# A change to a kernel

A Trainium2 kernel in Tile. Each change is traced through the code before it is run; then its result is given, and at the end why.

## The inputs

From the reference program:

~~~python
D_MODEL = 1024
BATCH = 1
SEQ = 1024
DEPTH = 2
A_HEADS = 4
A_DK = 128
A_DV = 128
A_KD = A_HEADS * A_DK
A_WIDTH = A_HEADS * A_DV
A_CHUNK = 64
B_Q_HEADS = 8
B_KV_HEADS = 2
B_HEAD_DIM = 64
B_WIDTH = B_Q_HEADS * B_HEAD_DIM
B_KV_WIDTH = B_KV_HEADS * B_HEAD_DIM
WINDOW = 128
ROPE_DIM = B_HEAD_DIM // 4
ROPE_THETA = 500000.0
AB_IN_WIDTH = 2 * A_KD + 2 * A_WIDTH + B_WIDTH + 2 * B_KV_WIDTH
AB_OUT_WIDTH = A_WIDTH + B_WIDTH
POOL_WINDOWS = (2, 4, 8, 16)
POOL_GROUPS = 4
POOL_GROUP = D_MODEL // POOL_GROUPS
D_FF = 2816
CONV_WIDTH = 3
N_EVEN = (DEPTH + 1) // 2
N_ODD = DEPTH // 2
ALPHA = (2.0 * DEPTH) ** 0.25
BETA = (8.0 * DEPTH) ** -0.25
LN_EPS = 1e-5
RMS_EPS = 1e-6
kernel_name = "hybrid_hgrn2_swa_pool_convffn_deepnorm"
F32 = jnp.float32
_drawn_inputs = setup_inputs
def setup_inputs(seed: int = 0) -> dict:
    key = jax.random.key(seed)
    ks = jax.random.split(key, 20)
    n = jax.random.normal
    D = D_MODEL
    x = n(ks[0], (BATCH, SEQ, D), F32)
    c = n(ks[1], (BATCH, D), F32)
    offs = jax.random.randint(ks[2], (BATCH, 1), 0, 4096, dtype=jnp.int32)
    positions = offs + jnp.arange(SEQ, dtype=jnp.int32)[None, :]
    ada_w = n(ks[3], (DEPTH, D, 6 * D), F32) * D ** -0.5
    ada_b = 0.02 * n(ks[4], (DEPTH, 6 * D), F32)
    ln_g = 1.0 + 0.02 * n(ks[5], (DEPTH, 2, D), F32)
    ln_b = 0.02 * n(ks[6], (DEPTH, 2, D), F32)
    ab_w_in = n(ks[7], (N_EVEN, D, AB_IN_WIDTH), F32) * D ** -0.5
    ab_w_out = n(ks[8], (N_EVEN, AB_OUT_WIDTH, D), F32) * (AB_OUT_WIDTH ** -0.5 * BETA)
    hgrn_lb_raw = 0.5 * n(ks[9], (N_EVEN, A_KD), F32)
    hgrn_norm_g = 1.0 + 0.02 * n(ks[10], (N_EVEN, A_DV), F32)
    attn_sinks = 0.5 * n(ks[11], (N_EVEN, B_Q_HEADS), F32)
    pool_w = n(ks[12], (N_ODD, POOL_GROUPS, POOL_GROUP, POOL_GROUP), F32) * (POOL_GROUP ** -0.5 * BETA)
    pool_scale = 1.0 + 0.02 * n(ks[13], (N_ODD, D), F32)
    ffn_w_up = n(ks[14], (DEPTH, D, 2 * D_FF), F32) * D ** -0.5
    ffn_conv_w = n(ks[15], (DEPTH, CONV_WIDTH, D_FF), F32) * CONV_WIDTH ** -0.5
    ffn_conv_b = 0.02 * n(ks[16], (DEPTH, D_FF), F32)
    ffn_w_down = n(ks[17], (DEPTH, D_FF, D), F32) * (D_FF ** -0.5 * BETA)
    return {"x": x, "c": c, "positions": positions, "ada_w": ada_w, "ada_b": ada_b,
            "ln_g": ln_g, "ln_b": ln_b, "ab_w_in": ab_w_in, "ab_w_out": ab_w_out,
            "hgrn_lb_raw": hgrn_lb_raw, "hgrn_norm_g": hgrn_norm_g, "attn_sinks": attn_sinks,
            "pool_w": pool_w, "pool_scale": pool_scale, "ffn_w_up": ffn_w_up,
            "ffn_conv_w": ffn_conv_w, "ffn_conv_b": ffn_conv_b, "ffn_w_down": ffn_w_down}
def setup_inputs(seed=0):
    import zlib
    import numpy as np
    out = dict(_drawn_inputs(seed))
    spreads = {}
    factors = {'ada_b': 2.831,
     'hgrn_norm_g': 25.859,
     'attn_sinks': 34.689,
     'pool_scale': 23.691,
     'ffn_conv_b': 8.0}
    for name, (base, spread) in spreads.items():
        noise = np.random.default_rng([zlib.crc32(name.encode()), seed]).standard_normal(out[name].shape)
        drawn = base * np.exp(spread * noise) if base else spread * noise
        out[name] = __import__('jax').numpy.asarray(drawn.astype(out[name].dtype))
    for name, factor in factors.items():
        out[name] = (out[name] * factor).astype(out[name].dtype)
    return out
~~~

## The kernel

This version passes the check below. Parts that the changes do not touch are left out, as marked.

~~~python
from contextlib import ExitStack
import numpy as np
import concourse.bass as bass
import concourse.tile as tile
from concourse import mybir
from concourse._compat import with_exitstack
F32 = mybir.dt.float32
F32R = mybir.dt.float32r
I32 = mybir.dt.int32
U8 = mybir.dt.uint8
AF = mybir.ActivationFunctionType
ALU = mybir.AluOpType
PSUM = bass.MemoryType.PSUM
P = 128
D = 1024
T = 1024
NH = 2
HT = T // NH
NT = HT // P
KT = D // P
FF = 2816
FT = FF // P
CHUNKS = ((0, 8), (8, 8), (16, 6))
HK = KT // 2
FP = FT // 2
DEPTH = 2
ALPHA = (2.0 * DEPTH) ** 0.25
LN_EPS = 1e-5
RMS_EPS = 1e-6
LEVELS = (1, 2, 4, 8, 16, 32, 64)
NEG = -1.0e30
TWO_PI = 2.0 * np.pi
INV_2PI = float(np.float32(1.0 / TWO_PI))
MAGIC = 12582912.0
C1 = 6.28125
C2 = float(np.float32(np.float16(TWO_PI - C1)))
C3 = float(np.float32(TWO_PI - C1 - C2))
PI_F = 3.1415925
T2_BUFS = 25
B4_BUFS = 10
A4_BUFS = 16
R_SWA = 1
R_HEAD = 0.9
R_NP = 3
WS_BUFS = 4
WH_BUFS = 4
AHEAD = 2
KEEP = 5
PIN = 1
EARLY = (16, 22)
EARLY_CONV = (0, 12)
FILL = 0.65
HEADS_Q = (0, 4, 1, 5, 2, 6, 3, 7)
@with_exitstack
def trunk(ctx: ExitStack, tc: tile.TileContext, a: dict, out: bass.AP):
    nc = tc.nc
    V, S, PE = nc.vector, nc.scalar, nc.tensor
    cp = ctx.enter_context(tc.tile_pool(name="cp", bufs=1))
    wp = ctx.enter_context(tc.tile_pool(name="wp", bufs=1))
    hp = ctx.enter_context(tc.tile_pool(name="hp", bufs=A4_BUFS))
    dp = ctx.enter_context(tc.tile_pool(name="dp", bufs=1, space=bass.MemoryType.DRAM))
    tp = ctx.enter_context(tc.tile_pool(name="tp", bufs=1))
    sp = ctx.enter_context(tc.tile_pool(name="sp", bufs=1))
    pm = ctx.enter_context(tc.tile_pool(name="pm", bufs=4, space=PSUM))
    pa = ctx.enter_context(tc.tile_pool(name="pa", bufs=4, space=PSUM))
    def t2(name, w=HT):
        return tp.tile([P, HT + 16], F32, tag="t2", name=name, bufs=T2_BUFS)[:, :w]
    def b4(name):
        return tp.tile([P, 1024], F32, tag="b4", name=name, bufs=B4_BUFS)
    def sm(shape, name, bufs=4, dt=F32):
        return sp.tile(shape, dt, tag=name, name=name, bufs=bufs)
    def mm(name):
        return pm.tile([P, 512], F32, tag="mm", name=name)
    def ax(name):
        return pa.tile([P, 512], F32, tag="ax", name=name)
    def col(t, i):
        return t[:, i : i + 1]
    active = []
    def start(gen, rate):
        active.append([gen, rate, 0])
        return gen
    def tick():
        for item in list(active):
            item[2] += item[1]
            while item[2] >= 1:
                item[2] -= 1
                with ExitStack() as order:
                    for i in behind:
                        order.enter_context(tc.issue_after(i.ins))
                    over = next(item[0], active) is active
                if over:
                    active.remove(item)
                    break
    def finish(gen=None, keep=0):
        if gen is not None:
            for _ in gen:
                pass
            active[:] = [x for x in active if x[0] is not gen]
        else:
            while len(active) > keep:
                for _ in active.pop(0)[0]:
                    pass
    def load(name, shape, dt=F32, src=None):
        t = cp.tile(shape, dt, tag=name, name=name)
        nc.sync.dma_start(t, a[name] if src is None else src)
        return t
    cb = load("c", [P, D], src=a["c"].broadcast_to([P, D]))
    S.activation(cb, cb, AF.Silu)
    adab = load("ada_bT", [P, 96])
    mean_f = t2("mean_f", P)
    V.memset(mean_f, 1.0 / D)
    mean_w = cp.tile([P, P], F32R, tag="mean_w", name="mean_w")
    S.copy(mean_w, mean_f)
    mean_c = mean_w[:, 0:1].bitcast(F32)
    mods = {
        (l, ch): cp.tile([P, KT], F32, tag=f"mod{l}{ch}", name=f"mod{l}{ch}")
        for l in range(DEPTH)
        for ch in range(6)
    }
    done = set()
    def ada_tile(l, ch, k):
        w = wp.tile([P, 1024], F32, tag="ws", name="adast", bufs=WS_BUFS)
        nc.sync.dma_start(w, a["ada_wT"][l, ch * KT + k])
        V.tensor_tensor_reduce(
            out=w, in0=w, in1=cb, scale=1.0, scalar=0.0, op0=ALU.mult, op1=ALU.add,
            accum_out=col(mods[l, ch], k),
        )
    def ada_bias(l, ch, k0=0, k1=KT):
        m = mods[l, ch][:, k0:k1]
        c0 = l * 48 + ch * KT
        V.tensor_tensor(m, m, adab[:, c0 + k0 : c0 + k1], ALU.add)
    def ada_iter():
        for l, ch in ((0, 2), (0, 4), (0, 3), (0, 5), (1, 1), (1, 0), (1, 2), (1, 4), (1, 3), (1, 5)):
            for k in range(KT):
                ada_tile(l, ch, k)
                if k == KT - 1:
                    ada_bias(l, ch)
                    done.add((l, ch))
                yield
    filler = ada_iter()
    pace = [FILL, 0]
    def fill():
        pace[1] += pace[0]
        while pace[1] >= 1:
            pace[1] -= 1
            next(filler, None)
    def need(*keys):
        while not all(k in done for k in keys):
            next(filler)
    def wgran(src, n=1024, hl=None):
        st = wp.tile([P, 1024], F32, tag="ws", name="wst", bufs=WS_BUFS)
        nc.sync.dma_start(st[:, :n], src)
        return parts(st, n, hl)
    def again(src, key, n, hl):
        if hl is None:
            t = wp.tile([P, 2, 1024], F32R, tag="wh", name="whl", bufs=WH_BUFS)
            hl = (t[:, 0, :], t[:, 1, :])
        nc.sync.dma_start(hl[1][:, :n].bitcast(F32), wlo[key])
        st = wp.tile([P, 1024], F32, tag="ws", name="wst", bufs=WS_BUFS)
        nc.sync.dma_start(st[:, :n], src)
        S.copy(hl[0][:, :n], st[:, :n])
        return hl
    wlo = {}
    def parts(st, n=1024, hl=None):
        if hl is None:
            t = wp.tile([P, 2, 1024], F32R, tag="wh", name="whl", bufs=WH_BUFS)
            hl = (t[:, 0, :], t[:, 1, :])
        made[:] = split(hl[0][:, :n], hl[1][:, :n], st[:, :n])
        return hl
    made = []
    behind = []
    worder = []
    for hf in range(NH):
        if hf:
            worder += [("w_tok", g, i) for i in range(2) for g in range(3)]
        for hd in range(4):
            if hf or hd:
                worder += [("w_feat", 2 * hd), ("w_feat", 2 * hd + 1)]
            worder += [("w_tok", 3 + hd, 0), ("w_tok", 3 + hd, 1)]
    for hf in range(NH):
        worder += [("w_out", j) for j in range(KT)]
    for l in range(DEPTH):
        worder += [("w_up", l, i) for i in range(EARLY[l])]
        worder += [("late", l, i) for i in range(EARLY[l])]
        worder += [("pair", l, i) for i in range(EARLY[l], FT)]
        for hf in range(NH):
            final = (l, hf) == (DEPTH - 1, NH - 1)
            for g in range(KT // 2):
                for c0, n in CHUNKS[:2] if final else CHUNKS:
                    worder += [("w_dn", l, hf, j, c0, n) for j in (2 * g, 2 * g + 1)]
            if final:
                worder += [("w_dn", l, hf, j, *CHUNKS[2]) for j in range(KT)]
    fetched = []
    splits = {}
    def stage(src):
        st = wp.tile([P, 1024], F32, tag="ws", name="wst", bufs=WS_BUFS)
        nc.sync.dma_start(st, src)
        return st
    def pair_weights(l, i, whole):
        wa, wb = stage(a["w_up"][l, i]), stage(a["w_up"][l, FT + i])
        a11, a12, a21, a22 = wa[:, :512], wa[:, 512:], wb[:, :512], wb[:, 512:]
        ga = parts(wa) if whole else None
        f = wp.tile([P, 1024], F32, tag="ws", name="wsum", bufs=WS_BUFS)
        V.tensor_tensor(f[:, :512], a21, a22, ALU.add)
        V.tensor_tensor(f[:, 512:], f[:, :512], a11, ALU.subtract)
        s4 = t2("s4")
        V.tensor_tensor(s4, a12, f[:, 512:], ALU.subtract)
        V.tensor_tensor(a21, a11, a21, ALU.subtract)
        gf = parts(f)
# ... lines 210 to 212 left out
        half = lambda g, i: tuple(x[:, i * 512 : (i + 1) * 512] for x in g)
        g = {"s1": half(gf, 0), "s2": half(gf, 1), "s3": half(gb, 0), "a22": half(gb, 1), "s4": gs}
        if whole:
            g |= {"a11": half(ga, 0), "a12": half(ga, 1)}
# ... lines 217 to 239 left out
    def weight(*key, ahead=AHEAD):
        while len(fetched) < ahead + 1 and worder:
            fetch()
        k, w = fetched.pop(0)
        assert k == key, (k, key)
        return w
    def split(hi, lo, src):
        return S.copy(hi, src), V.tensor_tensor(lo, src, hi.bitcast(F32), ALU.subtract)
    PASSES = ((0, 0), (0, 1), (1, 0))
    def gemm(ps, w, act, nk):
        n = nk * len(PASSES)
        i = 0
        for k in range(nk):
            for wi, hi in PASSES:
                PE.matmul(ps, w[wi][:, k * P : (k + 1) * P], act(k, hi), start=i == 0, stop=i == n - 1)
                i += 1
            if k == (nk + 2) // 3 - 1 or k == (2 * nk + 2) // 3 - 1:
                tick()
        fill()
    def rsqrt(v, n, name):
        y = sm([P, NT], name + "y")[:, :n]
        t = sm([P, NT], name + "t")[:, :n]
        V.tensor_scalar(y.bitcast(I32), v.bitcast(I32), 1, None, ALU.logical_shift_right)
        V.tensor_scalar(y.bitcast(I32), y.bitcast(I32), -1.0, float(0x5F3759DF), ALU.mult, ALU.add)
        for _ in range(3):
            V.scalar_tensor_tensor(t, y, -0.5, y, ALU.mult, ALU.mult)
            V.tensor_tensor(t, t, v, ALU.mult)
            V.scalar_tensor_tensor(y, t, 1.5, y, ALU.add, ALU.mult)
        return y
    def layer_norm(r, w=HT, s=None):
        if s is None:
            s = t2("lns")[:, :w]
            V.tensor_tensor(s, r[0], r[1], ALU.add)
# ... lines 273 to 276 left out
        mu = ax("mu")[:, :w]
        if w < HT:
            PE.matmul(mu, mean_w.bitcast(F32), s, start=True, stop=True)
        else:
# ... lines 281 to 313 left out
    def ln_vecs(i, l, sc, sh):
        g, b = lng[:, i * KT : (i + 1) * KT], lnb[:, i * KT : (i + 1) * KT]
        q = [cp.tile([P, KT], F32, tag=f"v{i}{z}", name=f"v{i}{z}") for z in range(4)]
        o = cp.tile([P, KT], F32, tag=f"v{i}o", name=f"v{i}o")
        V.tensor_scalar(o, mods[l, sc], 1.0, None, ALU.add)
        V.tensor_tensor(q[0], g, o, ALU.mult)
        V.tensor_tensor(q[1], b, o, ALU.mult)
        V.tensor_tensor(q[1], q[1], mods[l, sh], ALU.add)
        V.tensor_scalar(q[2], g, ALPHA, None, ALU.mult)
        V.tensor_scalar(q[3], b, ALPHA, None, ALU.mult)
        return q
    def modulate(n, j, sv, tv, hl, act=False, keep=None):
        hf = t2("hf")
        S.activation(hl[j][:, 0, :], n, AF.Identity, bias=col(tv, j), scale=col(sv, j))
        if act:
            S.activation(hf, n, AF.Identity, bias=col(tv, j), scale=col(sv, j))
        else:
            V.tensor_scalar(hf, n, col(sv, j), col(tv, j), ALU.mult, ALU.add)
        V.tensor_tensor(hl[j][:, 1, :], hf, hl[j][:, 0, :].bitcast(F32), ALU.subtract)
        if keep is not None:
            (nc.scalar if act else nc.sync).dma_start(keep, hf)
    def a4(name):
        return hp.tile([P, 1024], F32R, tag="a4", name=name)
    def two(t):
        return t.rearrange("p (two t) -> p two t", two=2)
    def hl8(name):
        return [two(a4(f"{name}_{j}")) for j in range(KT)]
    s0 = cp.tile([P, KT], F32, tag="s0", name="s0")
    t0 = mods[0, 0]
    h0 = [hl8("h0_0"), None]
    def load_h0(hf):
        for k in range(KT):
            x = t2("x0")
            nc.sync.dma_start(x, a["xT"][hf, k])
            modulate(x, k, s0, t0, h0[hf])
            yield
    def first_h0():
        for k in range(KT):
            for ch in (1, 0):
                ada_tile(0, ch, k)
                ada_bias(0, ch, k, k + 1)
            V.tensor_scalar(col(s0, k), col(mods[0, 1], k), 1.0, None, ALU.add)
            x = t2("x0")
            nc.sync.dma_start(x, a["xT"][0, k])
            modulate(x, k, s0, t0, h0[0], act=k > 0)
            yield
    def tok_products(ps, w, h, k, t, first, last):
        for pi, (wi, hi) in enumerate(PASSES):
            PE.matmul(
                ps[t // 2][:, (t % 2) * 256 : (t % 2 + 1) * 256],
                h[k][:, hi, t * P : (t + 1) * P],
                w[wi][:, (k % 4) * 256 : (k % 4 + 1) * 256],
                start=first and pi == 0 and t % 2 == 0,
                stop=last and pi == 2 and t % 2 == 1,
            )
    def swa_tiles(hf):
        z = [b4(f"z{g}_{hf}").rearrange("p (t c) -> p t c", t=NT) for g in range(3)]
        ps = [[mm("zt"), mm("zt")], [mm("zt"), ax("zt")], [ax("zt"), ax("zt")]]
        return z, ps
    def swa_copy(z, ps):
        for g in (0, 2, 1):
            for t in range(0, NT, 2):
                put = V.tensor_copy if t else S.copy
                put(z[g][:, t : t + 2, :], ps[g][t // 2].rearrange("p (t c) -> p t c", t=2))
# ... lines 378 to 392 left out
    def first_in():
        h = h0[0]
        z, ps = swa_tiles(0)
        pf = [mm("af"), ax("aq")]
        more = [(a4("w0"), a4("w0")) for i in range(4)]
        feed = first_h0()
# ... lines 399 to 426 left out
    def head_in(hd, hf, pf=None):
        h = h0[hf]
        act = lambda k, hi: h[k][:, hi, :]
        if pf is None:
            ps = mm("af")
            gemm(ps, weight("w_feat", 2 * hd), act, KT)
        else:
# ... lines 434 to 439 left out
        tick()
        if pf is None:
            ps = mm("aq")
            gemm(ps, weight("w_feat", 2 * hd + 1), act, KT)
        else:
# ... lines 445 to 451 left out
        for t in range(0, NT, 2):
            ps = mm("zt")
            for u in range(2):
                i = 0
# ... lines 456 to 478 left out
    icnt = cp.tile([P, 4, 16], F32, tag="icnt", name="icnt")
    nc.sync.dma_start(icnt, a["icnt"].broadcast_to([P, 4, 16]))
    lmask = cp.tile([P, 7 * 256], U8, tag="lmask", name="lmask")
    for i in range(2):
        st = wp.tile([P, 1024], F32, tag="ws", name="lmst", bufs=WS_BUFS)
# ... lines 484 to 488 left out
    nsink = cp.tile([P, 8], F32, tag="nsink", name="nsink")
    V.tensor_scalar(nsink, sink, -1.0, None, ALU.mult)
    raw = load("lb_raw", [P, 4])
    lb = cp.tile([P, 4], F32, tag="lb", name="lb")
    omlb = cp.tile([P, 4], F32, tag="omlb", name="omlb")
    lbr = cp.tile([P, 4], F32, tag="lbr", name="lbr")
# ... lines 495 to 501 left out
    posf = cp.tile([P, 8], F32, tag="posf", name="posf")
    V.tensor_copy(posf, posi)
    freq = load("freq", [P, 8], src=a["freq"].broadcast_to([P, 8]))
    ang = cp.tile([P, 8, 8], F32, tag="ang", name="ang")
    kk = cp.tile([P, 8, 8], F32, tag="kk", name="kk")
    sin = cp.tile([P, 8, 8], F32, tag="sin", name="sin")
    cos = cp.tile([P, 8, 8], F32, tag="cos", name="cos")
# ... lines 509 to 525 left out
    ob = {}
    og = {}
    kTs = {}
    zkv = {}
# ... lines 530 to 543 left out
    def mixer_swa(z, hf):
# ... lines 545 to 561 left out
        def queries(t):
            qp = ax("qp")
            for j in range(4):
                PE.transpose(qp[:, j * P : (j + 1) * P], z[j // 2][:, t, (j % 2) * P : (j % 2 + 1) * P], ident)
            qT = t2("qT")
            S.copy(qT, qp)
            return qT
        def scores(t, qT):
# ... lines 570 to 572 left out
            elif t == 0:
                srcs = [(0, 1, kTs[hf - 1][:, HT - P : HT]), (1, 1, kT[:, 0:P])]
            else:
                srcs = [(0, 2, kT[:, (t - 1) * P : (t + 1) * P])]
# ... lines 577 to 614 left out
            V.tensor_tensor(es, es, rs, ALU.add)
            V.reciprocal(es, es)
            for kv in range(2):
                for j in range(4):
                    V.tensor_scalar(
                        p[kv][:, j, lo:256], p[kv][:, j, lo:256], col(es, kv * 4 + j), None, ALU.mult
                    )
            return p
        def turn(t, kv, p):
            r = []
            for kb in (1,) if hf * NT + t == 0 else (0, 1):
                tpz = ax("tpz")
                for j in range(4):
                    PE.transpose(tpz[:, j * P : (j + 1) * P], p[:, j, kb * P : (kb + 1) * P], ident)
                pT = t2("pT")
                if kb:
                    V.tensor_copy(pT, tpz)
                else:
                    S.copy(pT, tpz)
                r.append((kv, kb, pT))
            return r
        def values(t, parts):
            op = ax("op")
            for kb in (0, 1):
                for kv, kb_, pT in parts:
                    if kb_ != kb:
                        continue
                    half, blk = (hf, t) if kb else (hf, t - 1) if t else (hf - 1, NT - 1)
                    vv = zkv[half][:, blk, kv * 64 : kv * 64 + 64]
                    PE.matmul(
                        op[kv * 64 : kv * 64 + 64, :], vv, pT, start=kb == 0 or len(parts) == 2, stop=kb == 1
                    )
            opv = op.rearrange("p (g q) -> p g q", g=4)
            for i in range(2):
                S.copy(o[i][:, :, t * P : (t + 1) * P], opv[:, 2 * i : 2 * i + 2, :])
        prev = None
        qT = queries(0)
        yield
        for t in range(NT):
            cur = yield from scores(t, qT)
            yield
            if prev is not None:
                parts = turn(t - 1, 0, prev[0])
                yield
                parts += turn(t - 1, 1, prev[1])
                yield
            if t < NT - 1:
                qT = queries(t + 1)
                yield
            if prev is not None:
                values(t - 1, parts)
                yield
            prev = cur
        parts = turn(NT - 1, 0, prev[0])
        yield
        parts += turn(NT - 1, 1, prev[1])
        yield
        yield
        values(NT - 1, parts)
        yield
    def mixer_head(st, hd, hf):
        f, K, q, Q, z = st
        tot = t2("tot")
        att = t2("att")
        def level(lhs, rhs):
            ps = ax("att")
            for c in range(NT):
                s = slice(c * P, (c + 1) * P)
                PE.matmul(ps[:, s], lhs[:, s], rhs[:, s], start=True, stop=True)
            return ps
        ps = level(K, q)
        V.tensor_tensor(
            att.rearrange("p (c t) -> p c t", c=NT),
            ps.rearrange("p (c t) -> p c t", c=NT),
            ident.unsqueeze(1).broadcast_to([P, NT, P]),
            ALU.mult,
        )
        yield
        cur, off = f, 0
        for li, m in enumerate(LEVELS):
            nb = HT // (2 * m)
            ps = level(K, Q)
            view = lambda t, i: t.rearrange("p (b two m) -> p b two m", two=2, m=m)[:, :, i, :]
            pr = cur.rearrange("p (b two) -> p b two", two=2)
            t_first, t_second = pr[:, :, 0:1], pr[:, :, 1:2]
            V.tensor_tensor(view(Q, 1), view(Q, 1), t_first.broadcast_to([P, nb, m]), ALU.mult)
            V.tensor_tensor(view(K, 0), view(K, 0), t_second.broadcast_to([P, nb, m]), ALU.mult)
            nxt = tot[:, off : off + nb]
            off += nb
            V.tensor_tensor(nxt.unsqueeze(2), t_first, t_second, ALU.mult)
            cur = nxt
            V.copy_predicated(
                view(att, 1),
                lmask[:, li * 256 : (li + 1) * 256].rearrange("p (b m) -> p b m", m=m),
                view(ps, 1),
            )
            yield
        kp = ax("ktp")
        for c in range(NT):
            PE.transpose(kp[:, c * P : (c + 1) * P], K[:, c * P : (c + 1) * P], ident)
        kt = q
        S.copy(kt, kp)
        yield
        yield
        up = ax("up")
        for c in range(NT):
            if hf == NH - 1 and c == NT - 1:
                continue
            PE.matmul(up[:, c * P : (c + 1) * P], kt[:, c * P : (c + 1) * P], z[:, c, 0:P], start=True, stop=True)
        st_in = [states.get(hd)]
        for c in range(NT):
            if hf == NH - 1 and c == NT - 1:
                continue
            new = cp.tile([P, P], F32, tag="st", name="st", bufs=10)
            if st_in[c] is None:
                V.tensor_copy(new, up[:, 0:P])
            else:
                V.scalar_tensor_tensor(new, st_in[c], col(cur, c), up[:, c * P : (c + 1) * P], ALU.mult, ALU.add)
            st_in.append(new)
        states[hd] = st_in[-1]
        yield
        op = ax("ho")
        for c in range(NT):
            s = slice(c * P, (c + 1) * P)
            PE.matmul(op[:, s], att[:, s], z[:, c, 0:P], start=True, stop=st_in[c] is None)
            if st_in[c] is not None:
                PE.matmul(op[:, s], Q[:, s], st_in[c], start=False, stop=True)
            if c == 1:
                yield
        ssq = sm([P, NT], "ssq", 2)
        junk = sm([P, P], "junk", 1)
        for c in range(NT):
            S.activation(junk, op[:, c * P : (c + 1) * P], AF.Square, accum_out=col(ssq, c))
        V.tensor_scalar(ssq, ssq, 1.0 / P, RMS_EPS, ALU.mult, ALU.add)
        y = rsqrt(ssq, NT, "rms")
        sg = f
        sgv = sg.rearrange("p (c t) -> p c t", c=NT)
        S.activation(sgv, z[:, :, P:256], AF.Sigmoid)
        V.tensor_tensor(sgv, sgv, z[:, :, P:256], ALU.mult)
        V.tensor_tensor(sgv, sgv, normg.unsqueeze(1).broadcast_to([P, NT, P]), ALU.mult)
        yield
        o = t2("og")
        og[hf, hd] = o
        for c in range(NT):
            s = slice(c * P, (c + 1) * P)
            V.scalar_tensor_tensor(o[:, s], op[:, s], col(y, c), sg[:, s], ALU.mult, ALU.mult)
        yield
    def join_head(hf, hd):
        o = o_hl[hf]
        ps = ax("ogT")
        for c in range(NT):
            s = slice(c * P, (c + 1) * P)
            PE.transpose(ps[:, s], og[hf, hd][:, s], ident)
        split(o[hd][:, 0, :], o[hd][:, 1, :], ps)
    def join_swa(hf):
        o = o_hl[hf]
        for i in range(2):
            for g in range(2):
                j = 4 + 2 * i + g
                split(o[j][:, 0, :], o[j][:, 1, :], ob[hf][i][:, g, :])
    def swa_chain(z, hf):
        yield from mixer_swa(z, hf)
        while o_hl[hf] is None:
            yield
        join_swa(hf)
        yield
    def head_chain(st, hd, hf):
        yield from mixer_head(st, hd, hf)
        yield
        while o_hl[hf] is None:
            yield
        join_head(hf, hd)
        yield
    rs_ = [None, None]
    def outproj(hf):
        o = o_hl[hf]
        need((0, 2))
        rs_[hf] = r = [t2(f"r{hf}_{j}") for j in range(KT)]
        for j in range(KT):
            nc.sync.dma_start(r[j], a["xT"][hf, j])
            S.activation(r[j], r[j], AF.Copy, scale=ALPHA)
            ps = mm("op")
            gemm(ps, weight("w_out", j), lambda k, hi: o[k][:, hi, :], KT)
            V.scalar_tensor_tensor(r[j], ps, col(mods[0, 2], j), r[j], ALU.mult, ALU.add)
            tick()
    uh = cp.tile([P, FT, 2], F32, tag="uh", name="uh")
    hs = {}
    vecs = {}
    def ffn_prep(l, hf):
        n = rs_[hf]
        if (l, 4) not in vecs:
            need((l, 4), (l, 3))
            vecs[l, 4] = ln_vecs(2 * l, l, 4, 3)
        sv, tv, av, bv = vecs[l, 4]
        h = hs[hf] = [None if hf and j < HK else two(a4(f"hf{l}{hf}_{j}")) for j in range(KT)]
        for j in range(KT):
            hsp[l, hf, j] = dram(f"h{l}{hf}{j}")
            rsp[l, hf, j] = dram(f"r{l}{hf}{j}")
            if h[j] is None:
                f = t2("hf")
                S.activation(f, n[j], AF.Identity, bias=col(tv, j), scale=col(sv, j))
                nc.scalar.dma_start(hsp[l, hf, j], f)
            else:
                modulate(n[j], j, sv, tv, h, act=j % 2 == 0, keep=hsp[l, hf, j])
            S.activation(n[j], n[j], AF.Identity, bias=col(bv, j), scale=col(av, j))
            nc.scalar.dma_start(rsp[l, hf, j], n[j])
            yield
            yield
    hsp, rsp, hid = {}, {}, {}
    def dram(name, w=HT):
        return dp.tile([P, w], F32, tag=name, name=name)
    def hidden(l, hf, i):
        if (l, hf, i // 2) not in hid:
            hid[l, hf, i // 2] = dram(f"g{l}{hf}{i // 2}", 2 * HT)
        return hid[l, hf, i // 2][:, (i % 2) * HT : (i % 2 + 1) * HT]
    def conv(l, i, u, first, last):
        uc = t2("uc")
        S.activation(uc, u, AF.Identity, bias=col(cvb[l], i), scale=col(cvw[l], 2 * FT + i))
        for sh in (1, 2):
            cw = col(cvw[l], (2 - sh) * FT + i)
            V.scalar_tensor_tensor(uc[:, sh:], u[:, : HT - sh], cw, uc[:, sh:], ALU.mult, ALU.add)
            if first is not None:
                V.scalar_tensor_tensor(
                    uc[:, 0:sh], first[:, 2 - sh : 2], cw, uc[:, 0:sh], ALU.mult, ALU.add
                )
        if last is not None:
            S.copy(last, u[:, HT - 2 : HT])
        S.activation(uc, uc, AF.Silu)
        return uc
    right = {}
    def forms(l):
        for nm in ("t1", "t2", "t4", "t3"):
            right[nm] = []
        def blocks(k):
            b = [t2("hb") for _ in range(4)]
            for t, (hf, k_) in zip(b, ((0, k), (1, k), (1, HK + k), (0, HK + k))):
                nc.sync.dma_start(t, hsp[l, hf, k_])
            return b
        nxt = blocks(0)
        yield
        for k in range(HK):
            b11, b12, b22, b21 = nxt
            if k < HK - 1:
                nxt = blocks(k + 1)
            yield
            V.tensor_tensor(b11, b12, b11, ALU.subtract)
            t = two(b4("t1").bitcast(F32R))
            split(t[:, 0, :], t[:, 1, :], b11)
            right["t1"].append((t[:, 0, :], t[:, 1, :]))
            yield
            V.tensor_tensor(b11, b22, b11, ALU.subtract)
            t = two(b4("t2").bitcast(F32R))
            split(t[:, 0, :], t[:, 1, :], b11)
            right["t2"].append((t[:, 0, :], t[:, 1, :]))
            yield
            V.tensor_tensor(b21, b21, b11, ALU.subtract)
            t = [t2("t4").bitcast(F32R) for _ in range(2)]
            split(t[0], t[1], b21)
            right["t4"].append(t)
            yield
            V.tensor_tensor(b12, b22, b12, ALU.subtract)
            t = two(a4("t3"))
            split(t[:, 0, :], t[:, 1, :], b12)
            right["t3"].append((t[:, 0, :], t[:, 1, :]))
            yield
    def product(ps, w, blk, start, stop):
        for k in range(HK):
            for pi, (wi, hi) in enumerate(PASSES):
                PE.matmul(
                    ps, w[wi][:, k * P : (k + 1) * P], blk[k][hi],
                    start=start and k == pi == 0, stop=stop and k == HK - 1 and pi == 2,
                    skip_group_check=True,
                )
            if k == 1:
                tick()
        fill()
        tick()
    def half_blocks(hf):
        b = [h if h is None else (h[:, 0, :], h[:, 1, :]) for h in hs[hf]]
        return b[:HK], b[HK:]
    kept = {}
    def early(l):
        b11, b21 = half_blocks(0)
        prev = None
        def end(q):
            i, w, x = q
            product(x, w[1], b21, False, True)
            if i < EARLY_CONV[l]:
                uc = t2("u1")
                S.copy(uc, x)
                S.copy(uh[:, i, :], uc[:, HT - 2 : HT])
            else:
                uc = conv(l, i, x, None, uh[:, i, :])
            kept[l, i, 1] = dram(f"e{l}{i}")
            nc.scalar.dma_start(kept[l, i, 1], uc)
        for i in range(EARLY[l]):
            g = weight("w_up", l, i, ahead=3)
            w = [tuple(z[:, q * 512 : (q + 1) * 512] for z in g) for q in range(2)]
            behind[:] = splits.get(("w_up", l, i + PIN), [])
            x, s1 = mm("px"), t2("s1")
            product(x, w[0], b11, True, True)
            S.copy(s1, x)
            kept[l, i, 0] = dram(f"s{l}{i}")
            nc.scalar.dma_start(kept[l, i, 0], s1)
            if prev is not None:
                end(prev)
            prev = i, w, x
        behind.clear()
        end(prev)
    def paired(l):
        b11, b21 = half_blocks(0)
        _, b22 = half_blocks(1)
        prev = None
        def load_kept(i):
            if i < EARLY[l]:
                t = t2("s1"), t2("u1")
                for q in range(2):
                    nc.sync.dma_start(t[q], kept[l, i, q])
                return t
        nxt = load_kept(0)
        def end1(q):
            i, w, y, z, u1, uc1, u2, v2 = q
            product(y, w["a22"], right["t4"], False, True)
            V.tensor_tensor(uc1, uc1, y, ALU.mult)
            nc.sync.dma_start(hidden(l, 0, i), uc1)
        def end2(q):
            i, w, y, z, u1, uc1, u2, v2 = q
            product(z, w["s4"], b22, False, True)
            V.tensor_tensor(u2, u2, z, ALU.add)
            uc2 = conv(l, i, u2, uh[:, i, :] if i < EARLY[l] else u1[:, HT - 2 : HT], None)
            V.tensor_tensor(uc2, uc2, v2, ALU.mult)
            nc.sync.dma_start(hidden(l, 1, i), uc2)
        for i in range(FT):
            late = i < EARLY[l]
            w = weight("late" if late else "pair", l, i, ahead=1)
            x, y, z = None if late else mm("px"), mm("py"), ax("pz")
            u2, v2 = t2("u2"), t2("v2")
            if late:
                s1, u1 = nxt
                nxt = load_kept(i + 1)
                S.copy(y, s1)
            else:
                u1 = t2("u1")
                product(x, w["a11"], b11, True, True)
                S.copy(y, x)
                if prev is not None:
                    end1(prev)
            product(y, w["s2"], right["t2"], False, True)
            S.copy(u2, y)
            if prev is not None:
                (end1 if late else end2)(prev)
            product(z, w["s1"], right["t1"], True, True)
            S.copy(v2, z)
            if late:
                if prev is not None:
                    end2(prev)
            else:
                product(x, w["a12"], b21, False, True)
                S.copy(u1, x)
            product(y, w["s3"], right["t3"], False, True)
            V.tensor_tensor(v2, v2, y, ALU.add)
            uc1 = u1 if late and i >= EARLY_CONV[l] else conv(l, i, u1, None, None)
            prev = i, w, y, z, u1, uc1, u2, v2
        end1(prev)
        end2(prev)
    gated = {}
    def down(l, hf):
        need((l, 5))
        final = (l, hf) == (DEPTH - 1, NH - 1)
        g = gated.setdefault((l, hf), [])
        nxt = gated.setdefault((l, hf + 1), [])
        def load_hidden(g=g, hf=hf):
            kp = len(g)
            st = stage(hid[l, hf, kp])
            g.append(parts(st, 1024, (a4("gh"), a4("gl")) if kp < 8 else tuple(b4("gt").bitcast(F32R) for _ in "hl")))
        def act(k, hi, q0=0, q1=HT):
            return g[k // 2][hi][:, (k % 2) * HT + q0 : (k % 2) * HT + q1]
        n = rs_[hf] = [t2(f"r{l}{hf}_{j}") for j in range(KT)]
        for j0 in range(0, KT, 2):
            ps = [mm("pd"), mm("pd")]
            for j in (j0, j0 + 1):
                nc.sync.dma_start(n[j], rsp[l, hf, j])
            last_k = CHUNKS[1 if final else 2]
            for c0, nk in CHUNKS[:2] if final else CHUNKS:
                w = [weight("w_dn", l, hf, j, c0, nk) for j in (j0, j0 + 1)]
                for k in range(c0, c0 + nk):
                    while len(g) < min(FP, k // 2 + 3):
                        load_hidden()
                    for jj in range(2):
                        for pi, (wi, hi) in enumerate(PASSES):
                            PE.matmul(
                                ps[jj], w[jj][wi][:, (k - c0) * P : (k - c0 + 1) * P], act(k, hi),
                                start=k == pi == 0, stop=k == sum(last_k) - 1 and pi == 2,
                            )
                    tick()
                    if k % 4 == 3:
                        fill()
                    if hf == 0 and j0 == KT - 2 and k % 2:
                        load_hidden(nxt, 1)
            for jj, j in enumerate((j0, j0 + 1)):
                V.scalar_tensor_tensor(n[j], ps[jj], col(mods[l, 5], j), n[j], ALU.mult, ALU.add)
        if not final:
            return
        c0, nk = CHUNKS[2]
        while len(g) < FP:
            load_hidden()
        wd = []
        for q0, q1 in ((0, HT // 2), (HT // 2, HT)):
            s = t2("lnt")[:, : q1 - q0]
            for j in range(KT):
                ps = mm("pd")
                if q0 == 0:
                    wd.append(weight("w_dn", l, hf, j, c0, nk, ahead=1))
                gemm(ps[:, : q1 - q0], wd[j], lambda k, hi: act(c0 + k, hi, q0, q1), nk)
                V.scalar_tensor_tensor(
                    n[j][:, q0:q1], ps[:, : q1 - q0], col(mods[l, 5], j), n[j][:, q0:q1], ALU.mult, ALU.add
                )
                if j == 1:
                    V.tensor_tensor(s, n[0][:, q0:q1], n[1][:, q0:q1], ALU.add)
                elif j > 1:
                    V.tensor_tensor(s, s, n[j][:, q0:q1], ALU.add)
                tick()
            start(last(hf, q0, q1, s), 100)
    hh = cp.tile([P, KT, 16], F32, tag="hh", name="hh")
    gps = cp.tile([P, KT], F32, tag="gps", name="gps")
    def pool_mix(hf):
        n = rs_[hf]
        if "pool" not in vecs:
            need((1, 1), (1, 0), (1, 2))
            vecs["pool"] = ln_vecs(1, 1, 1, 0)
            V.tensor_tensor(gps, pscale, mods[1, 2], ALU.mult)
        sv, tv, av, bv = vecs["pool"]
        W = HT + 16
        wg = None
        for gi in range(4):
            w = 2 << gi
            o = []
            for j in (2 * gi, 2 * gi + 1):
                he = t2("he", W)
                if hf == 0:
                    V.memset(he[:, 0:16], 0.0)
                else:
                    V.tensor_copy(he[:, 0:16], hh[:, j, :])
                S.activation(he[:, 16:], n[j], AF.Identity, bias=col(tv, j), scale=col(sv, j))
                if hf < NH - 1:
                    V.tensor_copy(hh[:, j, :], he[:, HT : HT + 16])
                S.activation(n[j], n[j], AF.Identity, bias=col(bv, j), scale=col(av, j))
                yield
                cur = he
                step = 1
                while step < w:
                    b = 16 - (w - 2 * step)
                    nx = t2("he2", W)
                    V.tensor_tensor(nx[:, b:], cur[:, b:], cur[:, b - step : W - step], ALU.add)
                    cur = nx
                    step *= 2
                    yield
                if hf == 0:
                    V.tensor_tensor(cur[:, 16:32], cur[:, 16:32], icnt[:, gi, :], ALU.mult)
                V.scalar_tensor_tensor(cur[:, 16:], cur[:, 16:], 1.0 / w, he[:, 16:], ALU.mult, ALU.subtract)
                t = two(b4("po").bitcast(F32R))
                split(t[:, 0, :], t[:, 1, :], cur[:, 16:])
                o.append(t)
                yield
            if gi % 2 == 0:
                wg = wgran(a["pool_w"][gi // 2])
            yield
            for u in range(2):
                ps = ax("pp")
                i = 0
                for k in range(2):
                    for wi, hi in PASSES:
                        b = (gi % 2) * 512 + k * 256 + u * P
                        PE.matmul(ps, wg[wi][:, b : b + P], o[k][:, hi, :], start=i == 0, stop=i == 5)
                        i += 1
                j = 2 * gi + u
                V.scalar_tensor_tensor(n[j], ps, col(gps, j), n[j], ALU.mult, ALU.add)
                yield
    def between(hf):
        yield from layer_norm(rs_[hf])
        yield from pool_mix(hf)
        yield from layer_norm(rs_[hf])
        yield from ffn_prep(1, hf)
    def last(hf, t0=0, t1=HT, s=None):
        r = [x[:, t0:t1] for x in rs_[hf]]
        yield from layer_norm(r, t1 - t0, s)
        for j in range(KT):
            i = 3 * KT + j
            if t1 == HT and s is not None and j % 2:
                V.tensor_scalar(r[j], r[j], col(lng, i), col(lnb, i), ALU.mult, ALU.add)
            else:
                S.activation(r[j], r[j], AF.Identity, bias=col(lnb, i), scale=col(lng, i))
            queue = nc.scalar if t1 - t0 < HT and t1 == HT and j % 2 else nc.sync
            queue.dma_start(out[j, :, hf * HT + t0 : hf * HT + t1], r[j])
            yield
    def norm_prep(hf):
        yield from layer_norm(rs_[hf])
        yield from ffn_prep(0, hf)
    def rest(gen, l):
        yield from gen
        yield from forms(l)
    h0[1] = hl8("h0_1")
    a_gens, b_gens = [], []
    for hf, gens in enumerate((a_gens, b_gens)):
        if hf:
            z_swa = swa_in(hf)
        gens.append(start(swa_chain(z_swa, hf), R_SWA))
        if hf == 0:
            start(load_h0(1), 0.5)
        for hd in range(4):
            st = head_in(hd, hf, pf if hf == hd == 0 else None)
            gens.append(start(head_chain(st, hd, hf), R_HEAD))
        o_hl[hf] = hl8(f"o_{hf}")
    for g in a_gens:
        finish(g)
    outproj(0)
    for g in b_gens:
        finish(g)
    pa_ = start(norm_prep(0), R_NP)
# ... lines 1134 to 1137 left out
    for l in range(DEPTH):
# ... lines 1139 to 1143 left out
        down(l, 0)
        pa_ = start(last(0) if l == DEPTH - 1 else between(0), 2)
        down(l, 1)
        finish(pa_)
# ... lines 1148 to 1150 left out
def _layout(i):
    c = np.ascontiguousarray
    f = {}
    x = i["x"][0]
    f["xT"] = c(x.T.reshape(KT, P, NH, HT).transpose(2, 0, 1, 3))
    f["c"] = c(i["c"].reshape(1, D))
    f["ada_wT"] = c(i["ada_w"].transpose(0, 2, 1).reshape(DEPTH, 48, P, D))
# ... lines 1158 to 1188 left out
    for m in LEVELS:
        b = np.arange(P // (2 * m))
        on = (s[:, None] // (2 * m) == b[None, :]) & (s[:, None] % (2 * m) < m)
        masks.append(np.tile(np.repeat(on[:, :, None], m, axis=2).reshape(P, 64), (1, NT)))
# ... lines 1193 to 1200 left out
def kernel(**inputs):
# ... lines 1202 to 1205 left out
    aps = {
        k: nc.dram_tensor(f"in_{k}", v.shape, mybir.dt.from_np(v.dtype), kind="ExternalInput").ap()
        for k, v in arrays.items()
    }
    out = nc.dram_tensor("out_x", (KT, P, T), F32, kind="ExternalOutput").ap()
# ... lines 1211 to 1216 left out
~~~

## The check

Each version is built for the chip and then run in the instruction-level simulator with its race detector on. The run must end, and the outputs must be finite and agree with the reference within bounds. A version can fail by a data race, a semaphore race, a deadlock, NaN or inf, wrong values, a read of memory that it has not written, or a refusal by the build. The simulator fills memory that was never written with NaN and refuses most reads of bytes that still belong to an earlier tile. Tile gives a tile its slot at its first write; tiles of one tag take their slots in the order in which the code first writes them, while other ready work may be reordered; a deadlock over slots is found when the kernel is built.

## Change 1, to the kernel above

~~~diff
--- before.py
+++ after.py
@@ -36,7 +36,8 @@
 C2 = float(np.float32(np.float16(TWO_PI - C1)))
 C3 = float(np.float32(TWO_PI - C1 - C2))
 PI_F = 3.1415925
-T2_BUFS = 25
+T2_BUFS = 19
+E2_BUFS = 6
 B4_BUFS = 10
 A4_BUFS = 16
 R_SWA = 1
@@ -65,6 +66,8 @@
     pa = ctx.enter_context(tc.tile_pool(name="pa", bufs=4, space=PSUM))
     def t2(name, w=HT):
         return tp.tile([P, HT + 16], F32, tag="t2", name=name, bufs=T2_BUFS)[:, :w]
+    def e2(name):
+        return tp.tile([P, HT], F32, tag="e2", name=name, bufs=E2_BUFS)
     def b4(name):
         return tp.tile([P, 1024], F32, tag="b4", name=name, bufs=B4_BUFS)
     def sm(shape, name, bufs=4, dt=F32):
@@ -789,7 +792,7 @@
     def outproj(hf):
         o = o_hl[hf]
         need((0, 2))
-        rs_[hf] = r = [t2(f"r{hf}_{j}") for j in range(KT)]
+        rs_[hf] = r = [(t2 if hf or j >= 6 else e2)(f"r{hf}_{j}") for j in range(KT)]
         for j in range(KT):
             nc.sync.dma_start(r[j], a["xT"][hf, j])
             S.activation(r[j], r[j], AF.Copy, scale=ALPHA)
@@ -827,8 +830,9 @@
         if (l, hf, i // 2) not in hid:
             hid[l, hf, i // 2] = dram(f"g{l}{hf}{i // 2}", 2 * HT)
         return hid[l, hf, i // 2][:, (i % 2) * HT : (i % 2 + 1) * HT]
-    def conv(l, i, u, first, last):
-        uc = t2("uc")
+    def conv(l, i, u, first, last, uc=None):
+        if uc is None:
+            uc = t2("uc")
         S.activation(uc, u, AF.Identity, bias=col(cvb[l], i), scale=col(cvw[l], 2 * FT + i))
         for sh in (1, 2):
             cw = col(cvw[l], (2 - sh) * FT + i)
@@ -900,18 +904,18 @@
             i, w, x = q
             product(x, w[1], b21, False, True)
             if i < EARLY_CONV[l]:
-                uc = t2("u1")
+                uc = e2("u1")
                 S.copy(uc, x)
                 S.copy(uh[:, i, :], uc[:, HT - 2 : HT])
             else:
-                uc = conv(l, i, x, None, uh[:, i, :])
+                uc = conv(l, i, x, None, uh[:, i, :], e2("uc"))
             kept[l, i, 1] = dram(f"e{l}{i}")
             nc.scalar.dma_start(kept[l, i, 1], uc)
         for i in range(EARLY[l]):
             g = weight("w_up", l, i, ahead=3)
             w = [tuple(z[:, q * 512 : (q + 1) * 512] for z in g) for q in range(2)]
             behind[:] = splits.get(("w_up", l, i + PIN), [])
-            x, s1 = mm("px"), t2("s1")
+            x, s1 = mm("px"), e2("s1")
             product(x, w[0], b11, True, True)
             S.copy(s1, x)
             kept[l, i, 0] = dram(f"s{l}{i}")
@@ -927,7 +931,7 @@
         prev = None
         def load_kept(i):
             if i < EARLY[l]:
-                t = t2("s1"), t2("u1")
+                t = e2("s1"), e2("u1")
                 for q in range(2):
                     nc.sync.dma_start(t[q], kept[l, i, q])
                 return t
@@ -989,7 +993,7 @@
             g.append(parts(st, 1024, (a4("gh"), a4("gl")) if kp < 8 else tuple(b4("gt").bitcast(F32R) for _ in "hl")))
         def act(k, hi, q0=0, q1=HT):
             return g[k // 2][hi][:, (k % 2) * HT + q0 : (k % 2) * HT + q1]
-        n = rs_[hf] = [t2(f"r{l}{hf}_{j}") for j in range(KT)]
+        n = rs_[hf] = [(t2 if hf or j >= 6 else e2)(f"r{l}{hf}_{j}") for j in range(KT)]
         for j0 in range(0, KT, 2):
             ps = [mm("pd"), mm("pd")]
             for j in (j0, j0 + 1):
~~~

### Trace

1. Hunks in order.
 - `T2_BUFS` goes from 25 to 19 and `E2_BUFS = 6` is new.
 - `e2(name)` allocates `[P, HT]` F32 in pool `tp`, tag "e2", and returns the whole tile.
 - `outproj`: for hf=0, r0..r5 come from e2 and r6, r7 from t2; for hf=1 all eight come from t2.
 - `conv` gains an optional `uc`.
 - `early`: `u1`, `uc` and `s1` move to e2.
 - `paired`: `load_kept` takes both tiles from e2.
 - `down`: the same 6 + 2 division as `outproj`.
 - No PSUM tile, semaphore or DRAM name changes.

2. Space and operand legality. Old t2: 25 × 528 × 4 = 52800 bytes per partition. New: 19 × 2112 + 6 × 2048 = 40128 + 12288 = 52416 bytes, so SBUF use falls by 384. The old helper returned a slice and the new one a tile. Is a whole tile accepted where a slice was? `load` passes a `cp.tile` straight to `dma_start`, `S.copy(mean_w, mean_f)` takes a tile, and slicing such as `uc[:, sh:]` is used on tiles throughout. The width is 512. The uses that need HT+16 columns are `t2("he", W)` and `t2("he2", W)`, which stay in t2. No moved buffer is read past column 511: `uc[:, HT - 2 : HT]` ends at 512.

3. e2 in `outproj(0)`. Writes: `nc.sync.dma_start(r[j], ...)` for j=0..5 fill six empty slots. The readers are `norm_prep(0)`: `layer_norm(rs_[hf])`, then `ffn_prep(0, 0)`, ending with `nc.scalar.dma_start(rsp[l, hf, j], n[j])`. `outproj(1)` takes no e2 tile, so nothing asks for a seventh slot there. The next request is `early(0)`'s `e2("s1")`. Could it be traced before `norm_prep(0)` ends? `early` reads `half_blocks(0)`, which `ffn_prep(0, 0)` fills, so the generator must be complete by then for any version. Each s1 can then take a slot whose last reader, the spill DMA, is already in the code.

4. e2 in `early`. Trip i=0: s1_0 only. Trip 1: s1_1, then `end(prev)` gives uc_0. Each trip has two allocations and each tile ends in one store on `nc.scalar`. For l=0, `EARLY_CONV[0]` is 0, so all 16 go through `conv(l, i, x, None, uh[:, i, :], e2("uc"))`. For l=1, i=0..11 take `u1` and 12..21 take `uc`. Does the passed buffer get written before it is read? In `conv`, `S.activation(uc, u, ...)` writes all 512 columns first. Three trips of tiles fit in six slots and none needs a later e2 tile to be released. This closes.

5. e2 in `paired`. `nxt = load_kept(0)` takes s1_0 and u1_0. In trip i the code holds s1_i and u1_i, loads s1_{i+1} and u1_{i+1}, and may still hold u1_{i-1} as `uc1`, because `uc1 = u1 if late and i >= EARLY_CONV[l]`. That makes five of six. At middle trip i=10 with l=0 the new loads want two free slots of the tag: tiles are numbered 2i and 2i+1, so they are tiles 22 and 23. Trip 8's pair is done by then: u1_8's last reader is `end1(prev)` inside trip 9, already traced. At l=0, i=15, `load_kept(16)` returns None. At l=1, `load_kept(22)` returns None. Does `end2` need u1 longer? For i < EARLY it reads `uh[:, i, :]` instead. Five live against six slots closes it.

6. e2 in `down(l, 0)`. n[0..5] are loaded from `rsp` two at a time, after `end1(prev)` and `end2(prev)`. They are held through `between(0)` or `last(0)` while `down(l, 1)` runs. `down(l, 1)` uses t2 only. `finish(pa_)` follows `down(l, 1)`, so for l=0 all six have their final readers, the spills, before `early(1)` asks for e2. For l=1 they end in the stores to `out`. No overlap of more than six is found.

7. Now t2 at 19, in the residual phases. During `outproj(1)`: r1 takes 8, r0_6 and r0_7 take 2, and `norm_prep` adds a few temporaries (`lns`, `hf`; part of `layer_norm` is left out). About 15. In `down(l, 1)` with `between(0)`: n takes 8, the rest of r0 takes 2, plus `he`, two `he2` and layer-norm temporaries: again about 15. The old count here was six higher, out of 25, so the moved r0 tiles exactly cover the loss.

8. t2 with `forms` beside `early`. `right["t4"]` grows by two per k to 8. Each k holds four `hb` and prefetches four. At k=2: 8 hb + 6 t4 = 14; at k=3: 4 + 8 = 12. The scratch of `early` is gone from t2. Only `s4` and its possible halves (in left-out lines) add to that, and those lines are not guessed at. This leaves five slots.

9. t2 in the non-late trips of `paired(0)`, i=16..21, where u1 remains t2. At the start of a trip: t4 8, and prev's u1, uc1, u2, v2 = 4, so 12, plus `s4`. At `end2`: 8, u1, u2, v2 of prev, u2 of this trip, `uc2` = 13. Suppose the left-out `gs` also used two t2 tiles per weight: sets i-1, i and i+1 would be 6, giving 13 + 6 = 19 at `end2`, and 12 + 6 + 1 = 19 at the fetch. Even this pessimistic reading reaches the limit without passing it.

10. t2 in the mixers, the phase that loses six slots with nothing moved before `outproj(0)`. A head holds up to f, K, q, Q, tot, att, and later og; attention holds kT and vv, qT and up to four pT. With two or three heads overlapping, the code-order live set may come near or above 19. Does that form a cycle? Release of K and q needs only `kp` and `up`; att and Q need only the `ho` matmuls; pT needs only `values`. These take no further t2 tile, and ready work may run ahead of a blocked first write. Among the tiles that do wait are f, until og is first written, half 0's og tiles, until `o_hl[0]` exists, and half 0's kT and vv, until half 1's attention reads them; o_0 needs `h0[0]` released, hence the later head inputs. That set is at most four og, kT and vv, plus a few f, well below 19. The pressure on tag "ax" (4 banks), where a `tpz` waits for a pT slot, can shorten the run-ahead; the exact tick counts lie in left-out lines of `head_in` and `scores`, so this place stays the open risk.

11. In `outproj(0)` with half 1's chains, only two residual tiles take t2. That leaves 17, the number the old code left after its eight, so the mixer tail there has no less room.

12. Ordering: all moved tiles keep the dependency tracking of pool tiles, and no manual wait was removed. `behind` still gates the same instructions.

13. Weighing: no uncovered read, bad operand or e2 overflow was found. The riskiest new use is `load_kept(i + 1)` in six slots, closed by u1_{i-2}'s last read in `end1` of trip i-1. The remaining doubt is a slot deadlock over 19 t2 tiles in the mixers, which the printed lines do not show. The forecast is a pass.

Verdict before the run: it passes the check (chance of passing: 73 in 100).

### Result

The version passed the check.

## Why change 1 passed

A near version deadlocked:

~~~text
DeadlockException: Deadlock detected!
Tile og_4599 (needed by I-4600, InstTensorScalarPtr from kernel.py::763) is waiting for a slot of tag 'e2' of pool 'tp' (bufs=6); all of that tag's slots are held by r0_0_4199, r0_1_4200, r0_2_4201, r0_3_4202, r0_4_4203, r0_5_4204.
Tile whl_4830 (needed by I-4831, InstTensorCopy from kernel.py::250) is waiting for a slot of tag 'wh' of pool 'wp' (bufs=4); all of that tag's slots are held by whl_4635, whl_4671, whl_4712, whl_4763.
Tile wst_5091 (needed by I-5092, InstDMACopy from kernel.py::155) is waiting for a slot of tag 'ws' of pool 'wp' (bufs=4); all of that tag's slots are held by wst_4828, wst_4892, wst_4986, wst_5058.
[cut]
~~~

From that version to this one:

~~~diff
--- before.py
+++ after.py
@@ -757,5 +757,5 @@
         V.tensor_tensor(sgv, sgv, normg.unsqueeze(1).broadcast_to([P, NT, P]), ALU.mult)
         yield
-        o = e2("og")
+        o = t2("og")
         og[hf, hd] = o
         for c in range(NT):
~~~

The easiest place to break is `outproj(0)`, where `e2("r0_0")` to `e2("r0_5")` fill all six e2 slots. Their last use is the spill `nc.scalar.dma_start(rsp[l, hf, j], n[j])` in `ffn_prep(0, 0)`, and `start(norm_prep(0), R_NP)` comes only after every half-1 chain is finished. By the message, at least one of those chains still has to write its `og` tile.

In this version `o = t2("og")` keeps `og` off that tag, so the next e2 request is `e2("s1")` in `early(0)`, which needs `norm_prep(0)`'s output anyway.

The near version differs only in `o = e2("og")`. Its message shows `og_4599` waiting for tag 'e2' while `r0_0_4199` to `r0_5_4204` hold all six slots. The 'wh' and 'ws' waits it lists are likely behind the cycle: `join_head` needs `og` before `outproj(1)` can consume weights. The message is cut, and the link that keeps `norm_prep(0)` from freeing the slots is not named.

On t2, the room beside the residuals is unchanged: 19 − 2 = 17 against 25 − 8 = 17.

The rule, from the code's slot counts and the message, is that a tile must not need a slot whose holders are freed only by work that depends on that tile.

On a chip. No chip run of this version is shown, and a pass in the simulator leaves that open.

The trace in hindsight. The forecast was right. Steps 3 and 11 decided it: no e2 request falls between r0 and `early`, and 17 t2 slots remain beside half 1's chains. Step 13 ranked `load_kept(i + 1)` as the riskiest use; its slot count holds, but step 3 never named `og` as the tile that had to stay out of e2, which the near run shows to be the sharp edge. Steps 7 to 10 rested partly on left-out lines (`layer_norm`, `pair_weights`, `head_in`, `scores`), and step 9's two-tile `gs` was a guess. The pass settles step 10's doubt about a deadlock over 19 t2 slots in this build; it does not confirm those live counts.

To carry over. When tiles are moved to a new small tag, find the phase in which long-lived tiles fill it, and check that no tile first written before their last reader, and needed by the work leading to that reader, asks for the same tag.
